# A change to a kernel

A Trainium2 kernel in raw Bass. Each change is traced through the code before it is run; then its result is given, and at the end why.

## The inputs

From the reference program:

~~~python
D_MODEL = 1024
BATCH = 1
SEQ = 512
DEPTH = 2
CHUNK = 64
N_MIXERS = 2
N_MLSTM = (DEPTH + 1) // 2
N_DIFF = DEPTH // 2
M_HEADS = 4
M_DK = D_MODEL // M_HEADS
M_DV = D_MODEL // M_HEADS
M_CONV = 4
M_IN_COLS = 2 * M_HEADS * M_DK + 2 * M_HEADS * M_DV + 2 * M_HEADS
D_HEADS = 8
D_HD = D_MODEL // (2 * D_HEADS)
D_VD = 2 * D_HD
D_IN_COLS = 3 * D_HEADS * D_VD
Q_BLOCK = 128
REL_BUCKETS = 32
REL_MAX_DIST = 128
D_FF = 2816
FFN_CONV = 3
LN_EPS = 1e-5
DEEPNORM_ALPHA = (2.0 * DEPTH) ** 0.25
DEEPNORM_BETA = (8.0 * DEPTH) ** -0.25
CTX_LEN = 256
GRID_W = 64
HEAD_DIM = 64
N_HEADS = D_MODEL // HEAD_DIM
CONV_CH = D_MODEL // 2
FOURIER_CH = D_MODEL // 2
FOURIER_GROUP = 64
CONV_WIDTH = 3
WIN_ROWS = 8
WIN_COLS = 16
D_FF_2 = 4 * D_MODEL
N_MOD = 6
EPS = 1e-6
_drawn_inputs = setup_inputs
def setup_inputs(seed=0):
    out = dict(first_inputs(seed))
    for name, value in second_inputs(seed + 1).items():
        if name != "x":
            out[name + "_2"] = value
    return out
def setup_inputs(seed=0):
    import zlib
    import numpy as np
    out = dict(_drawn_inputs(seed))
    spreads = {}
    factors = {'m_conv_b': 8.0,
     'm_norm_g': 8.0,
     'd_norm_g': 8.0,
     'f_conv_b': 5.436,
     'ctx_2': 24.464,
     'norm_mix_g_2': 5.683,
     'norm_mlp_g_2': 37.688,
     'na_q_g_2': 200.0,
     'na_k_g_2': 200.0,
     'na_rpb_2': 200.0,
     'c_ctx_2': 8.0,
     'na_w_qkv_2': 8.0,
     'na_w_out_2': 8.0}
    for name, (base, spread) in spreads.items():
        noise = np.random.default_rng([zlib.crc32(name.encode()), seed]).standard_normal(out[name].shape)
        drawn = base * np.exp(spread * noise) if base else spread * noise
        out[name] = __import__('jax').numpy.asarray(drawn.astype(out[name].dtype))
    for name, factor in factors.items():
        out[name] = (out[name] * factor).astype(out[name].dtype)
    return out
~~~

## The kernel

This version passes the check below. Parts that the changes do not touch are left out, as marked.

~~~python
from contextlib import ExitStack
import numpy as np
import concourse.bass as bass
from concourse import mybir
F32 = mybir.dt.float32
F32R = mybir.dt.float32r
ALU = mybir.AluOpType
ACT = mybir.ActivationFunctionType
AX = mybir.AxisListType.X
ds = bass.ds
P = 128
D = 1024
KT = D // P
T = 512
C = 256
TC = T + C
FF = 2816
FT = FF // P
# ... lines 19 to 29 left out
NA_STRIP0 = (128, 64, 64, 0)
# ... lines 31 to 70 stand in the diff
    add("na_q", 8, 3, "u", 48)
    add("na_k", 8, 3, "u", 48, ctx=True)
# ... lines 73 to 84 stand in the diff
        at[name] = (n, n + width)
# ... lines 86 to 91 stand in the diff
    def __init__(self, engine, semaphore):
        self.engine, self.semaphore, self.count, self.offset = engine, semaphore, 0, 0
    def link(self, instruction):
        instruction.then_inc(self.semaphore, 1)
        self.count += 1
        self.engine.wait_ge(self.semaphore, self.offset + self.count)
    def enter(self, i, per):
        self.start, self.per, self.offset = self.count, per, i * per
    def leave(self, rounds):
        assert self.count - self.start == self.per, (self.count - self.start, self.per)
        self.count, self.offset = self.start + rounds * self.per, 0
# ... lines 103 to 108 stand in the diff
        if steps:
            steps.enter(0, per)
        body(0)
        if steps:
            steps.leave(1)
        first = 1
    if n > first:
        with engine.Fori(first, n) as i:
            if steps:
                steps.enter(i - first if first else i, per)
            body(i)
            if steps:
                steps.leave(n - first)
def build(nc, a, out, stage=8):
    with ExitStack() as stack:
        sem_made = {}
        def S(name):
            if name not in sem_made:
                sem_made[name] = stack.enter_context(nc.semaphore(name))
            return sem_made[name]
        KB = 1024
        base = (nc.sbuf_base + 511) // 512 * 512
        A_X = base
        A_CT = A_X + 16 * KB
        A_B = A_CT + 8 * KB
        A_Y = A_B + 48 * KB
        A_U = A_Y + 24 * KB
        A_W = A_U + 48 * KB
        A_RAW = A_W + 32 * KB
        A_ADA = A_RAW + 8 * KB
        A_T = A_ADA + 8 * KB
        A_C = A_T + 6 * KB
        def at(name, shape, offset, dtype=F32):
            return nc.alloc_sbuf_tensor_at(name, [P] + shape, dtype, offset=offset)
        XT = at("XT", [KT, T], A_X)
        CT = at("CT", [KT, C], A_CT)
        Hh = at("Hh", [KT, TC], A_B, F32R)
        Hl = at("Hl", [KT, TC], A_B + 24 * KB, F32R)
        Y = at("Y", [KT, TC], A_Y)
        Yx = at("Yx", [KT, T], A_Y)
        TG = at("TG", [2, T], A_Y + 16 * KB)
        TA2 = at("TA2", [2, T], A_Y + 20 * KB)
        Uh = at("Uh", [KT, TC], A_U, F32R)
        Ul = at("Ul", [KT, TC], A_U + 24 * KB, F32R)
        ZS = at("ZS", [TC], A_U)
# ... lines 154 to 160 stand in the diff
        SQ = at("SQ", [KT, T], A_B)
# ... lines 162 to 164 left out
        IDENT = at("IDENT", [P], o); o += 512
        MEAN = at("MEAN", [P], o); o += 512
# ... lines 167 to 174 stand in the diff
        COLS = at("COLS", [32], o); o += 128
# ... lines 176 to 178 left out
        SM = at("SM", [64], o); o += 256
        assert o <= nc.sbuf_usable_end, (o, nc.sbuf_usable_end)
        QK = at("QK", [16, T], A_B)
        VX = at("VX", [4, MH, DK + 2], A_B + 32 * KB)
        OS = at("OS", [KT, T], A_B + 49 * KB)
        GW = at("GW", [KT, P], A_B)
        GWh = at("GWh", [KT, P], A_B + 4 * KB, F32R)
        GWl = at("GWl", [KT, P], A_B + 8 * KB, F32R)
        GR = at("GR", [8, T], A_B + 32 * KB)
        GM = at("GM", [3, T], A_B + 65 * KB)
# ... lines 189 to 193 left out
        VD = at("VD", [4, D], A_B + 32 * KB)
# ... lines 195 to 211 left out
        QN = at("QN", [KT, T], A_CT)
        VN = at("VN", [9, D], A_B + 8 * KB)
        KN = at("KN", [KT, TC], A_B + 44 * KB)
# ... lines 215 to 218 left out
        NST = at("NST", [2, 384], A_U + 28 * KB)
# ... lines 220 to 226 stand in the diff
        block = stack.enter_context(nc.Block())
        phases = [p for p in PHASES]
        stop = {1: ("res", 0), 2: ("down", 0), 3: ("res", 1), 4: ("down", 1), 5: ("res2", 2), 6: ("down", 2),
                7: ("res2", 3), 8: ("down", 3)}[stage]
        last = max(n for n, p in enumerate(phases) if (p["kind"], p["layer"]) == stop)
        phases = phases[:last + 1]
        njobs = phases[-1]["j0"] + phases[-1]["n"]
        E_READY = {"u": "u_ready", "h": "h_ready", "o": "o_ready"}
        def peeled(p):
            return p["j0"] == 0 or (p["seen"] == 0 and p["kind"] in ("v", "up", "na_v"))
        def first(p, kind, layer):
            return p["kind"] == kind and p["layer"] == layer and not (p.get("group") or 0)
# ... lines 239 to 258 left out
        D_J_END = next(p["j0"] for p in PHASES if first(p, "res", 1))
# ... lines 260 to 288 stand in the diff
        def norm_pool(pool, p):
# ... lines 290 to 292 left out
                ins = pool.tensor_scalar(XT[:, t], XT[:, t], prm("ln_g", 8 * idx + t), prm("ln_b", 8 * idx + t),
                                         ALU.mult, ALU.add)
# ... lines 295 to 297 left out
        def _(pool):
# ... lines 299 to 319 left out
            for n, p in enumerate(phases):
                def body(i, p=p):
                    for u in range(4):
                        lo(i * 4 + (p["j0"] + u), u, u % 2)
# ... lines 324 to 329 left out
                if p["n"] > 4:
                    with pool.Fori(1, p["n"] // 4) as i:
                        body(i)
# ... lines 333 to 338 stand in the diff
                at_least(act, S("act_ss"), 4 * h + i - 1)
# ... lines 340 to 396 left out
        def after_act(act, p, ln_act, rms_act, steps):
# ... lines 398 to 400 left out
                return
# ... lines 402 to 407 stand in the diff
                        act.activation(UF[:, t, T:TC], CT[:, t], ACT.Square).then_inc(S("sq0"), 1)
# ... lines 409 to 412 left out
        def _(act):
            steps = Steps(act, S("act_step"))
            def round_hi(j, u):
                at_least(act, S("pe_job"), j - 3)
                act.wait_ge(S(f"raw_land{u % 2}"), (j // 2 * 16 + 16) if isinstance(j, int) else 0)
                act.activation(WH[:, u], RAW[:, u % 2], ACT.Copy).then_inc(S("hi_done"), 1)
            def round_next(i, p, u):
# ... lines 420 to 425 left out
# ... lines 426 to 436 stand in the diff
            for t in range(KT):
# ... lines 438 to 443 stand in the diff
            def ln_act(p, idx):
                k = idx
                for t in range(KT):
                    act.wait_ge(S("centred"), 8 * k + t + 1)
                    act.activation(SQ[:, t], XT[:, t], ACT.Square).then_inc(S("squared"), 1)
# ... lines 449 to 459 left out
            def rms_act(k, ctx):
# ... lines 461 to 466 left out
                for t in range(KT):
                    act.wait_ge(S("rms_normed"), 8 * k + t + 1)
                    for dst in (Uh, UF):
                        ins = act.activation(dst[:, t, 0:T], UF[:, t, 0:T], ACT.Identity, bias=B2[:, t, 0:1], scale=G2[:, t, 0:1])
                        if ctx:
                            ins = act.activation(dst[:, t, T:TC], UF[:, t, T:TC], ACT.Identity, bias=B2[:, t, 1:2],
                                                 scale=G2[:, t, 1:2])
                    ins.then_inc(S("uf_done"), 1)
            def epilogue(i, p, u):
                kind = p["kind"]
# ... lines 477 to 483 stand in the diff
                elif kind in ("v", "na_v"):
                    act.wait_ge(S("pe_job"), j + 1)
                    at_least(act, S("v_turned" + kind), jj - 1)
                    if kind == "v":
                        act.activation(TT[:, u % 2, 0:T], bank[:], ACT.Copy).then_inc(S("bank_read"), 1)
# ... lines 489 to 492 left out
                elif kind == "gate_o":
                    act.wait_ge(S("pe_job"), j + 1)
                    act.activation(flat(OS[:, ds(jl, 1)]), bank[:], ACT.Sigmoid).then_inc(S("bank_read"), 1)
                elif kind == "qkcopy":
# ... lines 497 to 509 stand in the diff
                    at_least(act, S("h_ready"), i * 4 + (p["hbase"] + u - 1))
# ... lines 511 to 545 left out
                elif kind in ("na_q", "na_k"):
# ... lines 547 to 552 left out
                    ins.then_inc(S("bank_read"), 1)
# ... lines 554 to 559 stand in the diff
                    act.wait_ge(S("pe_job"), p["j0"])
                    act.dma_start(SEL[:], a["sel"]).then_inc(S("sel_land"), 16)
                    act.wait_ge(S("gate_cols"), 1)
                    act.activation(FLOOR[:], COLS[:, 16:32], ACT.Exp, scale=-1.0).then_inc(S("floor"), 1)
# ... lines 564 to 623 left out
                def body(i, p=p):
                    for u in range(4):
                        round_next(i, p, u)
                        epilogue(i, p, u)
                n_rounds = p["n"] // 4
                if n == len(phases) - 1:
# ... lines 630 to 636 stand in the diff
# ... lines 637 to 713 left out
        def fourier_pe(pe):
            pe.wait_ge(S("bank_read"), F_J_END)
            pe.wait_ge(S("dft_land"), 48)
            for it in range(12):
# ... lines 718 to 725 stand in the diff
# ... lines 726 to 737 left out
        def neighbourhood_pe(pe):
# ... lines 739 to 786 left out
# ... lines 787 to 813 stand in the diff
                j = i * 4 + (p["j0"] + u)
                jj = i * 4 + (p["seen"] + u)
                pe.wait_ge(S("bank_read"), j + 1)
                if kind == "v":
                    at_least(pe, S("v_out"), jj - 1)
                    for b in range(4):
                        mm = pe.transpose(BANK[5 + u % 2][:, b * P:(b + 1) * P], TT[:, u % 2, b * P:(b + 1) * P], IDENT[:])
                else:
                    at_least(pe, S("vn_out"), 3 * jj)
                    starts = NA_VTILES + (T, T + P)
                    for b, s0 in enumerate(starts):
                        mm = pe.transpose(BANK[5 + b // 4][:, (b % 4) * P:(b % 4 + 1) * P], TT[:, u % 2, s0:s0 + P], IDENT[:])
                mm.then_inc(S("v_turned" + kind), 1)
            def stream(i, p):
# ... lines 828 to 851 stand in the diff
# ... lines 852 to 855 left out
            def rms_pe(k, ctx):
                pe.wait_ge(S("zsq_sum"), k)
                mm = pe.matmul(BANK[5][:], MEAN[:], ZS[:, 0:T], start=True, stop=True)
                if ctx:
                    mm = pe.matmul(BANK[6][:, 0:C], MEAN[:], ZS[:, T:TC], start=True, stop=True)
# ... lines 861 to 870 stand in the diff
# ... lines 871 to 873 left out
                if first(p, "res2", 2):
# ... lines 875 to 881 stand in the diff
                    if what[1] == 3 and p is not phases[-1]:
# ... lines 883 to 890 left out
        def _(dve):
# ... lines 892 to 904 stand in the diff
                g, b = (PRM[:, COL[n][0] + 8 * idx:COL[n][0] + 8 * idx + 8].rearrange("p (t a) -> p t a", a=1) for n in ("ln_g", "ln_b"))
# ... lines 906 to 908 left out
                link(dve.tensor_tensor(G2[:, :, 0:1], G2[:, :, 1:2], g, ALU.mult))
# ... lines 910 to 920 stand in the diff
                    dve.wait_ge(S("uf_done"), 8 * fill + t + 1)
# ... lines 922 to 928 stand in the diff
            dve.tensor_copy(B2[:, :, 0:1], mod(0, 0)).then_inc(S("g2_done"), 1)
# ... lines 930 to 937 stand in the diff
# ... lines 938 to 942 left out
# ... lines 943 to 951 stand in the diff
                    if back < taps - 1:
                        link(ins)
                ins.then_inc(S("bank_read"), 1)
# ... lines 955 to 975 left out
            def epilogue(i, p, u):
                kind = p["kind"]
                j = i * 4 + (p["j0"] + u)
# ... lines 979 to 990 stand in the diff
                    if p["layer"] == 0:
                        head, half = i * 2 + u // 2, u % 2
                        dst = VX[:, :, ds(head, 1), half * P:(half + 1) * P].rearrange("p b a n -> p b (a n)")
# ... lines 994 to 996 left out
                elif kind == "na_v":
                    dve.wait_ge(S("v_turnedna_v"), jj + 1)
                    for q in range(3):
                        n = 4 if q < 2 else 1
# ... lines 1001 to 1022 stand in the diff
# ... lines 1023 to 1039 left out
                    dve.sem_inc(S("bank_read"), 1)
# ... lines 1041 to 1068 left out
                elif kind == "ab":
# ... lines 1070 to 1073 left out
                        dve.tensor_tensor(APR[:, T + 2:T + 2 + C], AXT[:, T:TC], cbank[:, 0:C], ALU.mult).then_inc(S("bank_read"), 1)
# ... lines 1075 to 1082 left out
                    elif u == 2:
# ... lines 1084 to 1092 left out
                        dve.sem_inc(S("ab_lo"), 1)
# ... lines 1094 to 1107 stand in the diff
                dve.sem_inc(S("z_sum"), 1)
# ... lines 1109 to 1129 left out
            def rms(k, layer, vec, idx, ctx):
# ... lines 1131 to 1138 left out
                for t in range(KT):
# ... lines 1140 to 1143 left out
                    if t >= 1:
# ... lines 1145 to 1153 stand in the diff
                        n = 4 * h + i
                        dve.wait_ge(S("m_av"), n + 1)
                        bank = BANK[4 + i % 2]
# ... lines 1157 to 1317 left out
            for n, p in enumerate(phases):
                if first(p, "res", 0):
                    mlstm_dve()
                if first(p, "res", 1):
# ... lines 1322 to 1327 stand in the diff
                    fourier_dve()
                if first(p, "res2", 3):
                    neighbourhood_dve()
                if p["j0"] and p["kind"] in ("qk", "up", "mlp_up", "down", "res", "res2"):
                    dve.wait_ge(S("bank_read"), p["j0"])
                if p["kind"] in ("res", "res2") or (p["kind"] == "down" and p["last"]):
# ... lines 1334 to 1343 stand in the diff
                    ln(p, what[1], None)
# ... lines 1345 to 1361 left out
def feature_columns(v):
    return v.reshape(-1, P).T
def jobs(w, row_tiles, col_tiles):
    k, n = w.shape
    blocks = w.reshape(k // P, P, n // P, P)
    out = np.zeros((len(col_tiles), P, KT, P), w.dtype)
    for i, c in enumerate(col_tiles):
        out[i, :, :len(row_tiles)] = blocks[row_tiles, :, c].transpose(1, 0, 2)
    return out
# ... lines 1371 to 1375 left out
def layout(i):
# ... lines 1377 to 1380 left out
    every = list(range(KT))
    m_in = i["m_w_in"][0]
    st = [jobs(m_in[:, :4096], every, range(32)), jobs(i["m_w_out"][0], every, range(KT))]
    def ffn(l):
        for g in range(3):
            tiles = list(range(8 * g, min(8 * g + 8, FT)))
            st.append(jobs(i["f_w_up"][l], every, [c for t in tiles for c in (t, FT + t)]))
            st.append(jobs(i["f_w_down"][l], tiles, range(KT)))
# ... lines 1389 to 1398 left out
    st += [jobs(i["na_w_qkv_2"][0], every, range(24)), jobs(i["na_w_out_2"][0], every, range(KT))]
# ... lines 1400 to 1406 stand in the diff
    a["gw"] = gw.transpose(1, 0, 2)
# ... lines 1408 to 1415 stand in the diff
    put("ln_b", feature_columns(i["ln_b"].reshape(-1)))
# ... lines 1417 to 1455 left out
    for m, b in enumerate((0, 1, 3)):
        wq = 16 * b + w
        kc = NA_KEY0[b] // ROWS + np.arange(256) // ROWS
        lo = np.clip(wq - WIN // 2, 0, GRID - WIN)
        mask[:, m] = np.where((kc[None] >= lo[:, None]) & (kc[None] < lo[:, None] + WIN), 0.0, MASKED)
    a["nmask"] = mask
    return {k: np.ascontiguousarray(v) for k, v in a.items()}
STAGE = 8
def kernel(**inputs):
    import concourse.bacc as _bacc
    from concourse.bass_utils import run_bass_kernel_spmd as _run
# ... lines 1467 to 1473 left out
    xt = r.results[0]["out_xt"]
    return np.ascontiguousarray(xt.transpose(1, 0, 2).reshape(D, T).T)[None]
~~~

## The check

Each version is built for the chip and then run in the instruction-level simulator with its race detector on. The run must end, and the outputs must be finite and agree with the reference within bounds. A version can fail by a data race, a semaphore race, a deadlock, NaN or inf, wrong values, a read of memory that it has not written, or a refusal by the build. The simulator fills memory that was never written with NaN and refuses most reads of bytes that still belong to an earlier tile.

## Change 1, to the kernel above

~~~diff
--- before.py
+++ after.py
@@ -31,40 +31,39 @@
 NA_MASK = (0, 1, 1, 2)
 NA_VTILES = (0, 64, 128, 192, 256, 320, 384)
 def plan():
-    phases, j0, kinds = [], 0, {}
+    phases, j0, kinds, adas = [], 0, {}, [16]
     def add(kind, n, layer, src, fill, nk=KT, ctx=False, ada=None, **more):
         nonlocal j0
         phases.append(dict(kind=kind, n=n, layer=layer, src=src, fill=fill, nk=nk, ctx=ctx, ada=ada,
                            j0=j0, seen=kinds.get(kind, 0), **more))
         j0 += n
         kinds[kind] = kinds.get(kind, 0) + n
-        return ada + n if ada is not None else None
+        if ada is not None:
+            assert ada == adas[-1]
+            adas.append(ada + n)
     add("qk", 16, 0, "u", 0, ada=16)
     add("v", 8, 0, "u", 0, ada=32)
     add("gate_o", 8, 0, "u", 0, ada=40)
-    add("res", 8, 0, "o", 0, gate=2)
-    def ffn(layer, u_fill, h_fill):
-        a = 48 * (layer + 1)
+    add("res", 8, 0, "o", 0, gate=2, ada=48)
+    def ffn(layer, u_fill, h_fill, ada):
         for g in range(3):
             tiles = min(KT, FT - g * KT)
-            a2 = add("up", 2 * tiles, layer, "u", u_fill, ada=a if g < 2 else None, group=g)
-            a = add("down", KT, layer, "h", h_fill, nk=tiles, ada=a2, group=g, last=g == 2, gate=5)
+            up_ada, down_ada = ada[2 * g:2 * g + 2]
+            add("up", 2 * tiles, layer, "u", u_fill, ada=up_ada, group=g)
+            add("down", KT, layer, "h", h_fill, nk=tiles, ada=down_ada, group=g, last=g == 2, gate=5)
             h_fill += tiles
         return h_fill
-    h = ffn(0, 8, 0)
-    add("qkcopy", 16, 1, "u", 16)
-    add("v", 8, 1, "u", 16)
-    add("res", 8, 1, "o", 8, gate=2)
-    h = ffn(1, 24, h)
+    h = ffn(0, 8, 0, (56, 72, 80, 96, None, 104))
+    add("qkcopy", 16, 1, "u", 16, ada=112)
+    add("v", 8, 1, "u", 16, ada=128)
+    add("res", 8, 1, "o", 8, gate=2, ada=136)
+    h = ffn(1, 24, h, (144, 160, 168, 184, None, None))
     add("ab", 16, 2, "u", 32, ctx=True)
     add("res2", 8, 2, "o", 16, ctx=True, gate=2)
     def mlp(layer, u_fill, h_fill, ctx):
-        a = 48 * (layer + 1) if layer == 2 else None
         for g in range(MLP_GROUPS):
-            if g == 3:
-                a = None
-            a = add("mlp_up", KT, layer, "u", u_fill, ctx=ctx, ada=a, group=g)
-            a = add("down", KT, layer, "h", h_fill, ctx=ctx, ada=a, group=g, last=g == 3, gate=5)
+            add("mlp_up", KT, layer, "u", u_fill, ctx=ctx, group=g)
+            add("down", KT, layer, "h", h_fill, ctx=ctx, group=g, last=g == 3, gate=5)
             h_fill += KT
         return h_fill
     h = mlp(2, 40, h, True)
@@ -73,12 +72,13 @@
     add("na_v", 8, 3, "u", 48, ctx=True)
     add("res2", 8, 3, "o", 24, gate=2)
     mlp(3, 56, h, False)
+    assert adas[-1] == NADA
     return phases, j0
+NADA = 4 * 48
 PHASES, NJ = plan()
-NADA = 4 * 48
 def columns():
     at, n = {}, 0
-    for name, width in (("cvec", KT * 4), ("bada", 2 * NADA), ("ln_g", 4 * KT), ("ln_b", 4 * KT),
+    for name, width in (("bada", 2 * NADA), ("ln_g", 4 * KT), ("ln_b", 4 * KT),
                         ("mconv_w", 16 * 4), ("mconv_b", 16), ("mnorm_g", KT), ("dnorm_g", KT),
                         ("fconv_w", 2 * 3 * 2 * FT), ("fconv_b", 2 * 2 * FT), ("rms_g", 4 * KT),
                         ("abconv_w", 3 * 4), ("qg", 1), ("kg", 1), ("gate_b", 1), ("eps5", 1), ("eps6", 1)):
@@ -86,6 +86,8 @@
         n += width
     return at, n
 COL, NPRM = columns()
+def ada_width(a):
+    return 2 if 96 <= a < 160 else 1
 def flat(ap):
     return ap.rearrange("p a n -> p (a n)")
 class Steps:
@@ -103,6 +105,8 @@
 def at_least(engine, semaphore, value):
     if not (isinstance(value, int) and value <= 0):
         engine.wait_ge(semaphore, value)
+def is_first(i):
+    return isinstance(i, int) and i == 0
 def rounds(engine, n, body, peel=False, steps=None, per=0):
     first = 0
     if peel:
@@ -154,7 +158,9 @@
         WH = at("WH", [4, KT, P], A_W, F32R)
         WL = at("WL", [4, KT, P], A_W + 16 * KB, F32R)
         RAW = at("RAW", [2, KT, P], A_RAW)
-        ADA = at("ADA", [2, KT, P], A_ADA)
+        ADA = at("ADA", [2, D], A_ADA)
+        ADA0 = at("ADA0", [8, D], A_B + 16 * KB)
+        CB = at("CB", [2, D], A_CT)
         TT = at("TT", [2, TC], A_T)
         RS = at("RS", [TC], A_T)
         UF = at("UF", [KT, TC], A_Y)
@@ -167,8 +173,8 @@
         HALF = at("HALF", [P], o); o += 512
         TRI = at("TRI", [P], o); o += 512
         PRM = at("PRM", [NPRM], o); o += (4 * NPRM + 31) // 32 * 32
-        MOD = at("MOD", [2 * 48, 2], o); o += 768
-        CV = at("CV", [KT, 4], o); o += 128
+        MOD = at("MOD", [NADA, 2], o); o += 8 * NADA
+        AD = at("AD", [4, 2], o); o += 32
         G2 = at("G2", [KT, 2], o); o += 64
         B2 = at("B2", [KT, 2], o); o += 64
         GATE = at("GATE", [KT, 2], o); o += 64
@@ -220,7 +226,15 @@
         NBM = at("NBM", [2, 3, 256], A_U + 31 * KB)
         NMK = at("NMK", [3, 256], A_U + 37 * KB)
         NSQ = at("NSQ", [TC], A_U + 40 * KB)
-        BANK = [stack.enter_context(nc.psum_tensor(f"bank{b}", [P, T], F32)) for b in range(8)]
+        BANK = [stack.enter_context(nc.psum_tensor(f"bank{b}", [P, T], F32)) for b in range(2)]
+        JUNK = stack.enter_context(nc.psum_tensor("junk", [P, 2 * T], F32))
+        BANK += [JUNK[:, 0:T], JUNK[:, T:2 * T]]
+        BANK += [stack.enter_context(nc.psum_tensor(f"bank{b}", [P, T], F32)) for b in range(4, 8)]
+        def banks_of(p):
+            return (0, 1, 4, 7) if p["layer"] < 2 else (0, 1)
+        def bank_of(p, u):
+            b = banks_of(p)
+            return BANK[b[u % len(b)]]
         def prm(name, i=0, n=1):
             c = COL[name][0]
             return PRM[:, ds(c + i, n)]
@@ -260,29 +274,45 @@
         F_J_END = next(p["j0"] for p in PHASES if first(p, "res2", 2))
         @block.sync
         def _(sp):
-            sp.dma_start(PRM[:], a["prm"]).then_inc(S("prm_land"), 16)
-            sp.dma_start(XT[:], a["xt"]).then_inc(S("x_land"), 16)
+            sp.dma_start(CB[:, 0], a["cb"][0]).then_inc(S("cb_land"), 16)
             def load_raw(j, s):
                 at_least(sp, S("lo_done"), j - 1)
                 sp.dma_start(RAW[:, s], a["wst"][ds(j, 1)].rearrange("a p k n -> (a p) k n"))\
                     .then_inc(S(f"raw_land{s}"), 16)
             def load_ada(j, s):
                 at_least(sp, S("ada_done"), j - 1)
-                sp.dma_start(ADA[:, s], a["ast"][ds(j, 1)].rearrange("a p k n -> (a p) k n"))\
-                    .then_inc(S(f"ada_land{s}"), 16)
+                sp.dma_start(ADA[:, s], a["ast"][ds(j, 1)].rearrange("a p n -> (a p) n")).then_inc(S(f"ada_land{s}"), 16)
             for j in range(16):
-                load_ada(j, j % 2)
+                at_least(sp, S("ada_done"), j - 7)
+                sp.dma_start(ADA0[:, j % 8], a["ast"][j]).then_inc(S(f"ada_begin{j % 8}"), 16)
+                if j == 1:
+                    sp.dma_start(PRM[:], a["prm"]).then_inc(S("prm_land"), 16)
                 if j == 3:
-                    for n, (dst, name) in enumerate(((IDENT, "ident"), (MEAN, "mean"), (HALF, "half"), (TRI, "tri"),
-                                                     (GW, "gw"), (CT, "ct"))):
-                        sp.dma_start(dst[:], a[name]).then_inc(S("const_land"), 16)
+                    sp.dma_start(GW[:], a["gw"]).then_inc(S("gw_land"), 16)
+                if j == 7:
+                    sp.dma_start(XT[:], a["xt"]).then_inc(S("x_land"), 16)
+                if j in (10, 12):
+                    load_raw(j // 2 - 5, j // 2 - 5)
+            for dst, name in ((IDENT, "ident"), (MEAN, "mean"), (HALF, "half"), (TRI, "tri")):
+                sp.dma_start(dst[:], a[name]).then_inc(S("const_land"), 16)
+            pending = None
             for n, p in enumerate(phases):
-                def body(i, p=p):
+                def body(i, p=p, ada_before=None):
                     for u in range(4):
-                        load_raw(i * 4 + (p["j0"] + u), u % 2)
-                        if p["ada"] is not None:
-                            load_ada(i * 4 + (p["ada"] + u), u % 2)
-                rounds(sp, p["n"] // 4, body, peel=peeled(p))
+                        if not (p["j0"] == 0 and is_first(i) and u < 2):
+                            load_raw(i * 4 + (p["j0"] + u), u % 2)
+                        if ada_before is not None:
+                            load_ada(ada_before + u, u % 2)
+                        elif not is_first(i) and p["ada"] is not None:
+                            load_ada(i * 4 + (p["ada"] - 4 + u), u % 2)
+                body(0, ada_before=pending)
+                if p["n"] > 4:
+                    with sp.Fori(1, p["n"] // 4) as i:
+                        body(i)
+                pending = p["ada"] + p["n"] - 4 if p["ada"] is not None else None
+            if pending is not None:
+                for u in range(4):
+                    load_ada(pending + u, u % 2)
             sp.wait_ge(S("x_final"), KT)
             sp.dma_start(out, XT[:]).then_inc(S("out_land"), 16)
             sp.wait_ge(S("out_land"), 16)
@@ -333,6 +363,23 @@
                 before = p
             if norm_after(before) and norm_after(before)[0] == "ln" and norm_after(before)[1] < 3:
                 norm_pool(pool, before)
+        def ffn_gelu(act, j, half):
+            act.wait_ge(S("bank_read"), j + 1)
+            act.activation(TG[:, half], TG[:, half], ACT.Gelu).then_inc(S("gelu_done"), 1)
+        def ffn_hi(act, tile, pair, half):
+            act.wait_ge(S("ffn_prod"), pair + 1)
+            act.activation(flat(Hh[:, ds(tile, 1), 0:T]), TA2[:, half], ACT.Copy).then_inc(S("h_hi"), 1)
+        def ffn_prod(dve, pair, half):
+            dve.wait_ge(S("gelu_done"), pair + 1)
+            dve.tensor_tensor(TA2[:, half], TA2[:, half], TG[:, half], ALU.mult).then_inc(S("ffn_prod"), 1)
+        def ffn_lo(dve, tile, pair, half):
+            dve.wait_ge(S("h_hi"), pair + 1)
+            dve.tensor_tensor(flat(Hl[:, ds(tile, 1), 0:T]), TA2[:, half], flat(Hh[:, ds(tile, 1), 0:T]).bitcast(F32),
+                              ALU.subtract).then_inc(S("h_ready"), 1)
+        def ffn_conv(p, i, u):
+            c0, b0 = COL["fconv_w"][0] + 3 * 2 * FT * p["layer"], COL["fconv_b"][0] + 2 * FT * p["layer"]
+            tile = 8 * p["group"] + u // 2 + FT * (u % 2)
+            return lambda tap: PRM[:, ds(i * 6 + (c0 + 3 * tile + tap), 1)], PRM[:, ds(i * 2 + (b0 + tile), 1)]
         def mlstm_squares(act, h):
             for i in range(4):
                 act.wait_ge(S("m_h"), 4 * h + i + 1)
@@ -402,6 +449,7 @@
             if what[0] == "ln":
                 ln_act(p, what[1])
                 if what[1] == 3 and not is_last:
+                    act.wait_ge(S("ct_land"), 16)
                     for t in range(KT):
                         act.wait_ge(S("x_done"), 8 * 3 + t + 1)
                         act.activation(UF[:, t, 0:T], XT[:, t], ACT.Square)
@@ -426,11 +474,11 @@
                 act.wait_ge(S("pe_job"), i * 4 + (c - 3))
                 act.wait_ge(S(f"raw_land{c % 2}"), i * 32 + (c // 2 * 16 + 16))
                 act.activation(WH[:, c % 4], RAW[:, c % 2], ACT.Copy).then_inc(S("hi_done"), 1)
-            act.wait_ge(S("prm_land"), 16)
-            act.activation(CV[:], PRM[:, COL["cvec"][0]:COL["cvec"][1]], ACT.Silu).then_inc(S("cv_done"), 1)
-            act.wait_ge(S("const_land"), 16 * 6)
+            act.wait_ge(S("cb_land"), 16)
+            act.activation(CB[:, 0], CB[:, 0], ACT.Silu).then_inc(S("cb_ready"), 1)
+            act.wait_ge(S("gw_land"), 16)
             act.activation(GWh[:], GW[:], ACT.Copy).then_inc(S("gate_hi"), 1)
-            for j in range(3):
+            for j in range(2):
                 round_hi(j, j)
             act.wait_ge(S("x_land"), 16)
             act.wait_ge(S("g2_done"), 1)
@@ -438,6 +486,7 @@
                 act.activation(Uh[:, t, 0:T], XT[:, t], ACT.Identity, bias=B2[:, t, 0:1], scale=G2[:, t, 0:1])
                 act.activation(UF[:, t, 0:T], XT[:, t], ACT.Identity, bias=B2[:, t, 0:1], scale=G2[:, t, 0:1])\
                     .then_inc(S("uf_done"), 1)
+            round_hi(2, 2)
             act.wait_ge(S("gate_abs"), 1)
             steps.link(act.activation(GR[0:4, 2], GR[0:4, 1], ACT.Exp))
             act.activation(GR[0:4, 3], GR[0:4, 2], ACT.Ln, bias=1.0).then_inc(S("gate_ln"), 1)
@@ -477,7 +526,7 @@
                 j = i * 4 + (p["j0"] + u)
                 jj = i * 4 + (p["seen"] + u)
                 jl = i * 4 + u
-                bank, cbank = BANK[u % 2], BANK[2 + u % 2]
+                bank, cbank = bank_of(p, u), BANK[2 + u % 2]
                 if kind == "qk":
                     act.wait_ge(S("bank_read"), j + 1)
                     act.activation(flat(QK[:, ds(jl, 1)]), TT[:, u % 2, 0:T], ACT.Silu).then_inc(S("silu_done"), 1)
@@ -497,13 +546,17 @@
                     act.wait_ge(S("pe_job"), j + 1)
                     act.activation(flat(QD[:, ds(jl, 1)]), bank[:], ACT.Copy).then_inc(S("bank_read"), 1)
                 elif kind == "up":
-                    half = u // 2
-                    if u % 2:
-                        act.wait_ge(S("bank_read"), j + 1)
-                        act.activation(TG[:, half], TG[:, half], ACT.Gelu).then_inc(S("gelu_done"), 1)
-                        tile = i * 2 + half
-                        act.wait_ge(S("ffn_prod"), i * 2 + (p["seen"] // 2 + half + 1))
-                        act.activation(flat(Hh[:, ds(tile, 1), 0:T]), TA2[:, half], ACT.Copy).then_inc(S("h_hi"), 1)
+                    half, pair = u // 2, i * 2 + (p["seen"] // 2 + u // 2)
+                    act.wait_ge(S("pe_job"), j + 1)
+                    at_least(act, S("h_ready"), pair - 1)
+                    w, b = ffn_conv(p, i, u)
+                    act.activation((TG if u % 2 else TA2)[:, half], bank[:], ACT.Identity, bias=b, scale=w(2))\
+                        .then_inc(S("tap_done"), 1)
+                    if not (is_first(i) and half == 0):
+                        if u % 2 == 0:
+                            ffn_gelu(act, j - 1, (half - 1) % 2)
+                        else:
+                            ffn_hi(act, i * 2 + (half - 1), pair - 1, (half - 1) % 2)
                 elif kind == "mlp_up":
                     w = TC if p["ctx"] else T
                     act.wait_ge(S("pe_job"), j + 1)
@@ -554,6 +607,16 @@
             for n, p in enumerate(phases):
                 if p["kind"] in ("v", "gate_o", "qkcopy", "down", "ab", "na_q", "na_k", "na_v"):
                     act.wait_ge(S("bank_read"), p["j0"])
+                if p["ada"] == 96:
+                    act.wait_ge(S("ada_done"), 96)
+                    for w in range(2):
+                        act.dma_start(CB[:, w], a["cb"][1 + w]).then_inc(S("cb_land"), 16)
+                    act.wait_ge(S("cb_land"), 48)
+                    for w in range(2):
+                        act.activation(CB[:, w], CB[:, w], ACT.Silu).then_inc(S("cb_ready"), 1)
+                if p["kind"] == "down" and p["layer"] == 1 and p["last"]:
+                    act.wait_ge(S("ada_done"), NADA)
+                    act.dma_start(CT[:], a["ct"]).then_inc(S("ct_land"), 16)
                 if first(p, "v", 0):
                     act.wait_ge(S("silu_done"), 16)
                 if first(p, "res", 0):
@@ -630,7 +693,10 @@
                     rounds(act, n_rounds - 1, body)
                     body(n_rounds - 1)
                 else:
-                    rounds(act, n_rounds, body, peel=peeled(p))
+                    rounds(act, n_rounds, body, peel=peeled(p) or p["kind"] == "up")
+                if p["kind"] == "up":
+                    ffn_gelu(act, p["j0"] + p["n"] - 1, 1)
+                    ffn_hi(act, p["n"] // 2 - 1, (p["seen"] + p["n"]) // 2 - 1, 1)
                 after_act(act, p, ln_act, rms_act, steps)
         def turn_out(pe, src, count, ready, done, banks, free):
             for t in range(KT):
@@ -718,8 +784,6 @@
                 i_, half = divmod(it, 2)
                 if it >= 4:
                     pe.wait_ge(S("f_g_act" if it % 2 == 0 else "f_g_dve"), (it - 4) // 2 + 1)
-                elif it == 0:
-                    pe.wait_ge(S("ada_evac"), 36)
                 for q in range(2):
                     mm = pe.matmul(BANK[4 + it % 4][:, q * 256:(q + 1) * 256], FTT[:, 2 * half + q, i_ * P:(i_ + 1) * P],
                                    DCS[:], start=True, stop=True)
@@ -787,27 +851,11 @@
             turn_out(pe, ON, lambda t, b: 64, "n_o", "n_back", (4, 5, 6, 7), "o_lo_na")
         @block.tensor
         def _(pe):
-            def ada_job(aj, u, wait_evac):
-                pe.wait_ge(S(f"ada_land{u % 2}"), wait_evac[1])
-                if u == 0:
-                    at_least(pe, S("ada_evac"), wait_evac[0])
-                pair = 0 if wait_evac[2] < 2 else 2
-                for k in range(KT):
-                    mm = pe.matmul(BANK[4][:, 2 * u:2 * u + 2], ADA[:, u % 2, k], CV[:, k, pair:pair + 2],
-                                   start=k == 0, stop=k == KT - 1)
-                mm.then_inc(S("ada_done"), 1)
-            def ada_group(i, a0, u):
-                layer = a0 // 48
-                ada_job(None, u, (i + (a0 // 4), i * 32 + (16 * ((a0 + u) // 2) + 16), layer))
-            pe.wait_ge(S("cv_done"), 1)
-            for g in range(4):
-                for u in range(4):
-                    ada_group(g, 0, u)
             pe.wait_ge(S("gate_lo"), 1)
             for k in range(KT):
                 pe.wait_ge(S("u_ready"), k + 1)
                 for m, (w, x) in enumerate(((GWh, Uh), (GWh, Ul), (GWl, Uh))):
-                    mm = pe.matmul(BANK[7][:], w[:, k], x[:, k, 0:T], start=k == 0 and m == 0, stop=k == KT - 1 and m == 2)
+                    mm = pe.matmul(BANK[2][:], w[:, k], x[:, k, 0:T], start=k == 0 and m == 0, stop=k == KT - 1 and m == 2)
             mm.then_inc(S("gates_pe"), 1)
             def v_turn(i, p, u):
                 kind = p["kind"]
@@ -828,24 +876,20 @@
                 for u in range(4):
                     j = i * 4 + (p["j0"] + u)
                     pe.wait_ge(S("lo_done"), j + 1)
-                    at_least(pe, S("bank_read"), j - 1)
+                    at_least(pe, S("bank_read"), j + 1 - len(banks_of(p)))
                     ready = S(E_READY[p["src"]])
                     xh, xl = {"u": (Uh, Ul), "h": (Hh, Hl), "o": (OH2, OL2) if p["layer"] == 2 else (OH, OL)}[p["src"]]
                     for k in range(p["nk"]):
                         pe.wait_ge(ready, p["fill"] + k + 1)
                         st, en = k == 0, k == p["nk"] - 1
                         for m, (w, x) in enumerate(((WH, xh), (WH, xl), (WL, xh))):
-                            mm = pe.matmul(BANK[u % 2][:], w[:, u, k], x[:, k, 0:T], start=st and m == 0, stop=en and m == 2)
+                            mm = pe.matmul(bank_of(p, u)[:], w[:, u, k], x[:, k, 0:T], start=st and m == 0, stop=en and m == 2)
                             if p["ctx"]:
                                 mm = pe.matmul(BANK[2 + u % 2][:, 0:C], w[:, u, k], x[:, k, T:TC],
                                                start=st and m == 0, stop=en and m == 2)
                     mm.then_inc(S("pe_job"), 1)
-                    if p["ada"] is not None:
-                        ada_group(i, p["ada"], u)
-                    if p["kind"] in ("v", "na_v") and u >= 1:
+                    if p["kind"] in ("v", "na_v") and not (u == 0 and is_first(i)):
                         v_turn(i, p, u - 1)
-                if p["kind"] in ("v", "na_v"):
-                    v_turn(i, p, 3)
             def ln_pe(idx):
                 pe.wait_ge(S("z_sum"), idx + 1)
                 pe.matmul(BANK[5][:], MEAN[:], ZS[:, 0:T], start=True, stop=True).then_inc(S("mean_sum"), 1)
@@ -861,10 +905,11 @@
                 mm.then_inc(S("ms_sum"), 1)
             for n, p in enumerate(phases):
                 if first(p, "v", 0):
+                    pe.wait_ge(S("const_land"), 16 * 4)
                     pe.wait_ge(S("gate_rows"), 1)
                     for q in range(2):
                         for b in range(4):
-                            mm = pe.transpose(BANK[7][:, 16 * q + 4 * b:16 * q + 4 * b + 4], GM[0:4, 1 + q, b * P:(b + 1) * P],
+                            mm = pe.transpose(BANK[2][:, 16 * q + 4 * b:16 * q + 4 * b + 4], GM[0:4, 1 + q, b * P:(b + 1) * P],
                                               IDENT[0:4, 0:4])
                     mm.then_inc(S("gate_cols_pe"), 1)
                 if first(p, "res", 0):
@@ -875,7 +920,9 @@
                     fourier_pe(pe)
                 if first(p, "res2", 3):
                     neighbourhood_pe(pe)
-                rounds(pe, p["n"] // 4, lambda i, p=p: stream(i, p), peel=peeled(p))
+                rounds(pe, p["n"] // 4, lambda i, p=p: stream(i, p), peel=peeled(p) or p["kind"] in ("v", "na_v"))
+                if p["kind"] in ("v", "na_v"):
+                    v_turn(p["n"] // 4 - 1, p, 3)
                 what = norm_after(p)
                 if what and what[0] == "ln":
                     ln_pe(what[1])
@@ -892,13 +939,27 @@
             steps = Steps(dve, S("dve_step"))
             link = steps.link
             def mod(layer, vec, w=0, n=1):
-                m0 = (layer % 2) * 48 + vec * 8
+                m0 = layer * 48 + vec * 8
                 return MOD[:, m0:m0 + 8, w:w + n]
+            def ada_sum(i, a0, u, tile):
+                if u == 0:
+                    at_least(dve, S("ada_evac"), i + a0 // 4)
+                if ada_width(a0) == 2:
+                    dve.wait_ge(S("ada_done"), i * 4 + (a0 + u))
+                    dve.tensor_tensor_reduce(JUNK[:], tile, CB[:, 0], 1.0, 0.0, ALU.mult, ALU.add, AD[:, u, 0:1])
+                    dve.tensor_tensor_reduce(tile, tile, CB[:, 1], 1.0, 0.0, ALU.mult, ALU.add, AD[:, u, 1:2])\
+                        .then_inc(S("ada_done"), 1)
+                else:
+                    dve.tensor_tensor_reduce(tile, tile, CB[:, 0], 1.0, 0.0, ALU.mult, ALU.add, AD[:, u, 0:1])\
+                        .then_inc(S("ada_done"), 1)
+            def ada_job(i, a0, u):
+                dve.wait_ge(S(f"ada_land{u % 2}"), i * 32 + (16 * ((a0 - 16 + u) // 2) + 16))
+                ada_sum(i, a0, u, ADA[:, u % 2])
             def ada_out(i, a0):
-                m0 = a0 % 96
+                w = ada_width(a0)
                 dve.wait_ge(S("ada_done"), i * 4 + (a0 + 4))
-                dve.tensor_tensor(MOD[:, ds(i * 4 + m0, 4)], BANK[4][:, 0:8].rearrange("p (a b) -> p a b", b=2),
-                                  PRM[:, ds(i * 8 + (COL["bada"][0] + 2 * a0), 8)].rearrange("p (a b) -> p a b", b=2),
+                dve.tensor_tensor(MOD[:, ds(i * 4 + a0, 4), 0:w], AD[:, :, 0:w],
+                                  PRM[:, ds(i * 8 + (COL["bada"][0] + 2 * a0), 8)].rearrange("p (a b) -> p a b", b=2)[:, :, 0:w],
                                   ALU.add).then_inc(S("ada_evac"), 1)
             def ln_gains(layer, vec, idx):
                 dve.wait_ge(S("ada_evac"), 12 * (layer + 1))
@@ -910,11 +971,12 @@
             def rms_gains(layer, vec, idx):
                 dve.wait_ge(S("ada_evac"), 12 * (layer + 1))
                 c0 = COL["rms_g"][0] + 8 * idx
-                link(dve.tensor_scalar(G2[:], mod(layer, vec + 1, 0, 2), 1.0, None, ALU.add))
-                for w in range(2):
+                n = 1 if (layer, vec) == (3, 3) else 2
+                link(dve.tensor_scalar(G2[:, :, 0:n], mod(layer, vec + 1, 0, n), 1.0, None, ALU.add))
+                for w in range(n):
                     link(dve.tensor_tensor(G2[:, :, w:w + 1], G2[:, :, w:w + 1],
                                            PRM[:, c0:c0 + 8].rearrange("p (t a) -> p t a", a=1), ALU.mult))
-                link(dve.tensor_copy(B2[:], mod(layer, vec, 0, 2)))
+                link(dve.tensor_copy(B2[:, :, 0:n], mod(layer, vec, 0, n)))
             def u_lo(fill, ctx=False):
                 w = TC if ctx else T
                 for t in range(KT):
@@ -922,7 +984,12 @@
                     dve.tensor_tensor(Ul[:, t, 0:w], UF[:, t, 0:w], Uh[:, t, 0:w].bitcast(F32), ALU.subtract)\
                         .then_inc(S("u_ready"), 1)
             dve.wait_ge(S("prm_land"), 16)
+            dve.wait_ge(S("cb_ready"), 1)
             for g in range(4):
+                for u in range(4):
+                    j = 4 * g + u
+                    dve.wait_ge(S(f"ada_begin{j % 8}"), 16 * (j // 8 + 1))
+                    ada_sum(g, 0, u, ADA0[:, j % 8])
                 ada_out(g, 0)
             dve.wait_ge(S("ada_evac"), 4)
             link(dve.tensor_scalar(G2[:, :, 0:1], mod(0, 1), 1.0, None, ALU.add))
@@ -930,8 +997,8 @@
             u_lo(0)
             dve.wait_ge(S("gates_pe"), 1)
             gb = COL["gate_b"][0]
-            link(dve.tensor_scalar(GR[0:4, 0], BANK[7][0:4, :], PRM[0:4, gb:gb + 1], None, ALU.add))
-            link(dve.tensor_scalar(GR[0:4, 5], BANK[7][32:36, :], PRM[32:36, gb:gb + 1], None, ALU.add))
+            link(dve.tensor_scalar(GR[0:4, 0], BANK[2][0:4, :], PRM[0:4, gb:gb + 1], None, ALU.add))
+            link(dve.tensor_scalar(GR[0:4, 5], BANK[2][32:36, :], PRM[32:36, gb:gb + 1], None, ALU.add))
             dve.scalar_tensor_tensor(out=GR[0:4, 1], in0=GR[0:4, 5], scalar=-1.0, in1=GR[0:4, 5], op0=ALU.mult, op1=ALU.min)\
                 .then_inc(S("gate_abs"), 1)
             link(dve.tensor_scalar(GR[0:4, 4], GR[0:4, 5], 0.0, None, ALU.min))
@@ -943,9 +1010,9 @@
             dve.tensor_tensor(GM[0:4, 2], GR[0:4, 7], GM[0:4, 0], ALU.add).then_inc(S("gate_rows"), 1)
             dve.wait_ge(S("gate_rows"), 1)
             link(dve.memset(VX[:, :, :, DK:DK + 2], 1.0))
-            def conv(dst, bank, taps, weight, bias, j, final):
-                ops = []
-                link(dve.tensor_scalar(dst, bank[:], weight(taps - 1), bias, ALU.mult, ALU.add))
+            def conv(dst, bank, taps, weight, bias, begun=False):
+                if not begun:
+                    link(dve.tensor_scalar(dst, bank[:], weight(taps - 1), bias, ALU.mult, ALU.add))
                 for back in range(1, taps):
                     ins = dve.scalar_tensor_tensor(out=dst[:, back:T], in0=bank[:, 0:T - back], scalar=weight(taps - 1 - back),
                                                    in1=dst[:, back:T], op0=ALU.mult, op1=ALU.add)
@@ -979,12 +1046,12 @@
                 jj = i * 4 + (p["seen"] + u)
                 jl = i * 4 + u
                 w = TC if p["ctx"] else T
-                bank, cbank = BANK[u % 2], BANK[2 + u % 2]
+                bank, cbank = bank_of(p, u), BANK[2 + u % 2]
                 if kind == "qk":
                     dve.wait_ge(S("pe_job"), j + 1)
                     at_least(dve, S("silu_done"), jj - 1)
                     conv(TT[:, u % 2, 0:T], bank, 4, lambda k: PRM[:, ds(i * 16 + (COL["mconv_w"][0] + 4 * u + k), 1)],
-                         prm("mconv_b", jl), j, True)
+                         prm("mconv_b", jl))
                 elif kind == "v":
                     dve.wait_ge(S("v_turnedv"), jj + 1)
                     src = BANK[5 + u % 2][:].rearrange("p (b n) -> p b n", b=4)
@@ -1001,22 +1068,14 @@
                         dve.tensor_copy(VN[:, 4 * q:4 * q + n, ds(jl * P, P)],
                                         BANK[5 + q][:, 0:n * P].rearrange("p (b n) -> p b n", b=n)).then_inc(S("vn_out"), 1)
                 elif kind == "up":
-                    half = u // 2
-                    dve.wait_ge(S("pe_job"), j + 1)
-                    c0, b0 = COL["fconv_w"][0] + 3 * 2 * FT * p["layer"], COL["fconv_b"][0] + 2 * FT * p["layer"]
-                    tile0 = 8 * p["group"] + half + FT * (u % 2)
-                    dst = (TG if u % 2 else TA2)[:, half]
-                    if u % 2 == 0:
-                        at_least(dve, S("h_hi"), i * 2 + (p["seen"] // 2 + half - 1))
-                    conv(dst, bank, 3, lambda k: PRM[:, ds(i * 6 + (c0 + 3 * tile0 + k), 1)], PRM[:, ds(i * 2 + (b0 + tile0), 1)], j, True)
-                    if u % 2:
-                        pair = i * 2 + (p["seen"] // 2 + half)
-                        dve.wait_ge(S("gelu_done"), pair + 1)
-                        dve.tensor_tensor(TA2[:, half], TA2[:, half], TG[:, half], ALU.mult).then_inc(S("ffn_prod"), 1)
-                        dve.wait_ge(S("h_hi"), pair + 1)
-                        tile = i * 2 + half
-                        dve.tensor_tensor(flat(Hl[:, ds(tile, 1), 0:T]), TA2[:, half], flat(Hh[:, ds(tile, 1), 0:T]).bitcast(F32),
-                                          ALU.subtract).then_inc(S("h_ready"), 1)
+                    half, pair = u // 2, i * 2 + (p["seen"] // 2 + u // 2)
+                    dve.wait_ge(S("tap_done"), jj + 1)
+                    conv((TG if u % 2 else TA2)[:, half], bank, 3, *ffn_conv(p, i, u), begun=True)
+                    if not (is_first(i) and half == 0):
+                        if u % 2 == 0:
+                            ffn_prod(dve, pair - 1, (half - 1) % 2)
+                        else:
+                            ffn_lo(dve, i * 2 + (half - 1), pair - 1, (half - 1) % 2)
                 elif kind == "mlp_up":
                     dve.wait_ge(S("relu_done"), jj + 1)
                     ins = dve.scalar_tensor_tensor(out=TT[:, u % 2, 0:T], in0=bank[:], scalar=0.0, in1=TT[:, u % 2, 0:T],
@@ -1094,14 +1153,14 @@
                         dve.sem_inc(S("o_ready"), 1)
             def links(p):
                 kind = p["kind"]
-                return {"qk": 3 * 4, "up": 2 * 4, "res": 2 * 4, "res2": (3 if p["ctx"] else 2) * 4, "ab": 4 + 3,
+                return {"qk": 3 * 4, "up": 4, "res": 2 * 4, "res2": (3 if p["ctx"] else 2) * 4, "ab": 4 + 3,
                         "down": 0 if not p.get("last") else (3 * 4 if p["layer"] < 2 else (3 * 4 if p["layer"] == 2 else 4))}.get(kind, 0)
             def before_res(p):
                 dve.wait_ge(S("ada_evac"), 12 * (p["layer"] + 1))
                 if p["layer"] < 2 and (p["kind"] == "down" or p["layer"] == 1):
                     dve.wait_ge(S("x_done"), 8 * (2 * p["layer"] + (p["kind"] == "down")))
-                link(dve.tensor_scalar(GATE[:], MOD[:, (p["layer"] % 2) * 48 + p["gate"] * 8:(p["layer"] % 2) * 48 + p["gate"] * 8 + 8],
-                                       1.0 if p["layer"] < 2 else 0.0, None, ALU.add))
+                w = 2 if p["layer"] == 2 else 1
+                link(dve.tensor_scalar(GATE[:, :, 0:w], mod(p["layer"], p["gate"], 0, w), 1.0 if p["layer"] < 2 else 0.0, None, ALU.add))
                 link(dve.memset(ZS[:], 0.0))
             def ln(p, idx, nxt):
                 layer = p["layer"]
@@ -1145,9 +1204,6 @@
                         lo_one(4 + k, t - 1, ctx)
                 lo_one(4 + k, KT - 1, ctx)
             def mlstm_dve():
-                dve.wait_ge(S("gate_cols_pe"), 1)
-                link(dve.tensor_copy(COLS[:], BANK[7][:, 0:32]))
-                dve.sem_inc(S("gate_cols"), 1)
                 dve.wait_ge(S("floor"), 1)
                 def out_of(h):
                     for i in range(4):
@@ -1322,6 +1378,9 @@
                     dve.wait_ge(S("v_out"), 16)
                     dve.sem_inc(S("d_begin"), 1)
                     diff_dve()
+                if first(p, "v", 0):
+                    dve.wait_ge(S("gate_cols_pe"), 1)
+                    dve.tensor_copy(COLS[:], BANK[2][:, 0:32]).then_inc(S("gate_cols"), 1)
                 if first(p, "ab", 2):
                     link(dve.memset(APR[:], 0.0))
                 if first(p, "res2", 2):
@@ -1334,10 +1393,18 @@
                     before_res(p)
                 def body(i, p=p):
                     for u in range(4):
+                        if p["ada"] is not None:
+                            ada_job(i, p["ada"], u)
                         epilogue(i, p, u)
                     if p["ada"] is not None:
                         ada_out(i, p["ada"])
-                rounds(dve, p["n"] // 4, body, peel=peeled(p), steps=steps, per=links(p))
+                if p["ada"] == 96:
+                    dve.wait_ge(S("cb_ready"), 3)
+                rounds(dve, p["n"] // 4, body, peel=peeled(p) or p["kind"] == "up", steps=steps, per=links(p))
+                if p["kind"] == "up":
+                    pair = (p["seen"] + p["n"]) // 2 - 1
+                    ffn_prod(dve, pair, 1)
+                    ffn_lo(dve, p["n"] // 2 - 1, pair, 1)
                 what = norm_after(p)
                 is_last = p is phases[-1]
                 if what and what[0] == "ln":
@@ -1400,7 +1467,8 @@
     mlp(1)
     a["wst"] = np.concatenate(st)
     assert a["wst"].shape[0] == NJ
-    a["ast"] = np.concatenate([jobs(w, every, range(48)) for w in (*i["w_ada"], *i["ada_w_2"])])
+    a["ast"] = np.concatenate([w.T.reshape(48, P, D) for w in (*i["w_ada"], *i["ada_w_2"])])
+    a["cb"] = np.stack([np.broadcast_to(v.reshape(1, D), (P, D)) for v in (i["c"], i["c_2"], i["c_ctx_2"])])
     gw = np.zeros((KT, P, P), f)
     gw[:, :, 0:4] = m_in[:, 4096:4100].reshape(KT, P, 4)
     gw[:, :, 32:36] = m_in[:, 4100:4104].reshape(KT, P, 4)
@@ -1408,8 +1476,6 @@
     prm = np.zeros((P, NPRM), f)
     def put(name, v):
         prm[:, COL[name][0]:COL[name][1]] = v.reshape(P, -1)
-    c, c2, cc = (feature_columns(v) for v in (i["c"][0], i["c_2"][0], i["c_ctx_2"]))
-    put("cvec", np.stack([c, c, c2, cc], axis=2))
     bada = feature_columns(np.concatenate([*i["b_ada"], *i["ada_b_2"]]))
     put("bada", np.repeat(bada, 2, axis=1))
     put("ln_g", feature_columns(i["ln_g"].reshape(-1)))
~~~

### Trace

1. Hunks in order, no judgement.
   - `plan`: every `ada` start becomes explicit; `NADA` is 192; `cvec` is gone; `ada_width` is 2 for 96..159.
   - Memory: `ADA` is reshaped; `ADA0` is 32 KB at `A_B + 16 KB`; `CB` lies over `CT`; `MOD` has 192 entries; `AD` is new.
   - PSUM: `JUNK` is banks 2 and 3; `bank_of` gives 0, 1, 4, 7 for layers 0 and 1.
   - Sync: new prologue with `ada_begin0..7`, `gw_land`, `const_land` 64; ada loads lag by one round.
   - Act: silu on `CB`, late `CT` load, last conv tap of `up`, skewed `ffn_gelu` and `ffn_hi`.
   - PE: ada jobs are gone, gates move to bank 2, the window is four banks, `v_turn` is skewed.
   - DVE: ada by `tensor_tensor_reduce`, narrower `mod` reads, skewed `ffn_prod` and `ffn_lo`, `COLS` copied earlier.
   - Layout: `ast` is transposed, `cb` added.

2. Ada plan. 16+16=32, +8=40, +8=48, +8=56; ffn 0 gives 72, 80, 96, 104, then 112; qkcopy 128, v 136, res 144; ffn 1 gives 160, 168, 184, 192. Each start meets `assert ada == adas[-1]`, and the end meets `NADA`. Width changes fall at 96 and 160, both phase starts. Layer 3 needs two columns only for vectors 0 and 1, entries 144..159; `n = 1 if (layer, vec) == (3, 3) else 2` and `w = 2 if p["layer"] == 2 else 1` read nothing beyond what was written.

3. Prologue. Is an `ADA0` slot overwritten early? Load 8 waits `ada_done` 1, load 15 waits 8: each slot's previous user is counted. DVE waits `16 * (j // 8 + 1)` on eight separate semaphores. PRM, GW and XT are issued at j = 1, 3 and 7, before any wait on DVE, so DVE's `prm_land` and Act's `gw_land` cannot block the queue. `ADA0` overlays `GR` and `VX` (from 32 KB) and half of `QK` (16..32 KB). DVE writes `GR` only after `ada_evac` 4, hence after sixteen reductions, and `QK` follows a later `bank_read`. GW, GWh and GWl end at 12 KB. Bytes are ordered.

4. Dropped waits. Act no longer waits `prm_land`, yet reads conv weights from PRM. It waits `g2_done`, which DVE raises after `prm_land`. PE reads IDENT first at the gate transposes, now behind `const_land` 64, four loads. Pool's opening lines are left out; a wait there for `const_land` 96 cannot be excluded.

5. Steady ada loads. `ada_land` starts at job 16: a0=16, u=0 waits 16; i=1 waits 48, the third load of that slot. `load_ada(j)` waits `ada_done` j−1, the release of job j−2. Sync issues ada job m of a phase after raw job m+4. Can DVE's early `ada_job` close a cycle? Raw m+4 waits lo of m+2, hence hi of m+2, which Act does at job m−1 after its epilogue m−2. DVE has finished epilogue m−1 then. For m=2: raw 6 needs lo_done 5, hi 4, Act at u=1 after `bank_read` 1. That is satisfied.

6. The same at a phase end. For the last job of res 0, ada 55 follows raw j0'+3, so it needs lo of j0'+1. Hi of j0'+1 is prefetched at job n−2. Whether Pool runs `norm_pool` before its first body is in left-out lines. Act's prefetch at job n−1 already needs lo of j0' before the residual ends, so Pool's lo of j0' must precede the norm there. `pending = ada + n - 4` then feeds the next phase: 100..103 go into up group 2, whose own ada is None.

7. Replacing `CB`. Act waits `ada_done` 96 at down group 1; ada 95 needs raw j0'+3 and lo of j0'+1, both prefetched. The DMAs bring `cb_land` to 48; DVE waits `cb_ready` 3. `CT` is loaded after `ada_done` 192, and the squares wait `ct_land` 16. The overlay is closed.

8. `AD` and `JUNK`. For u=0 the wait is `ada_evac` ≥ i + a0//4, so the previous read of `AD` is done. In the wide form each step waits the earlier `ada_done` before rewriting `JUNK`. The output is fp32 to PSUM with both inputs in SBUF at partition 0, which is legal for VectorE. `[P, 1024]` spans two banks; the Trainium skill's PSUM page limits one bank per matmul, and does not forbid a wider VectorE write. Could PE touch banks 2 or 3 then? Layers 0 and 1 stream into 0, 1, 4, 7. For differential attention DVE raises `d_begin` after `ada_out`; whether its PE part waits on that is left out.

9. Four banks. Job j waits `bank_read` j−3, exactly the release of job j−4. Every phase length is a multiple of four, so u matches the bank. For kind `v`, `v_turn` uses 5 and 6. Banks 4 and 7 also serve mlstm: can its first matmul meet Act's sigmoid reading bank 7 in gate_o? The opening waits of its PE part are left out. On the far side, job u=0 of res waits all eight `o_ready` before u=2 touches bank 4. Gates in bank 2: DVE reads them before `gate_rows`, and the transposes wait for that.

10. Skewed `up`. u=0: Act writes `TA2[0]`, DVE adds two taps. u=1: `TG[0]` likewise. u=2: Act gelu waits `bank_read` j, DVE product waits `gelu_done` 1. u=3: `ffn_hi` waits `ffn_prod` 1, `ffn_lo` waits `h_hi` 1. Next trip, pair 2 waits `h_ready` 1 before rewriting `TA2[0]`; DVE raised it at u=3. In a Fori trip, half 0 gives tile `i*2 - 1` and half index 1, correct. The tail handles the last pair once, tile n//2−1. Each conv links once, so four per round, equal to `"up": 4`. `TA2` overlays UF; `pe_job` follows all `u_ready`.

11. Skewed `v_turn`. u=−1 gives `TT[1]` and bank 6, right for the previous u=3. With the two banks of na_v, job j+2 waits `bank_read` j+1, which Act supplies without the pending turn of j+1. No cycle appears.

12. Space. `MOD` adds 768, `AD` 32; PRM loses 128, `CV` 128: +544 bytes. The printed small tensors sum to 2048+3808+1536+32+192+128+256 = 8000, against about 10 KB left after 198 KB of regions. Remaining entries and the base are left out, so the total cannot be formed.

13. Layout. `w.T.reshape(48, P, D)` puts output feature 128a+p in partition p of tile a, matching `bada`. `cb` rows are c, c_2, c_ctx_2 in the order of `CB`.

14. No printed line yields a fault. The riskiest new access is the stream's use of banks 4 and 7, closed within streams by `at_least(pe, S("bank_read"), j + 1 - len(banks_of(p)))`; its border with mlstm rests on unseen waits. The forecast is a pass, with a race there as the main alternative, then a refusal for space.

Verdict before the run: it passes the check (chance of passing: 77 in 100).

### Result

The version passed the check.

## Why change 1 passed

A near version failed with a semaphore race:

~~~text
SemaphoreRace: The program ends on core 0 but no engine of the core is ordered after these semaphore increments. Wait for each on core 0 before the program ends (a plain Pool drain also waits for Pool's own DMAs):
  semaphore $172 ct_land: Activation (I-4003) (incremented it to 16)
~~~

From that version to this one:

~~~diff
--- before.py
+++ after.py
@@ -1527,5 +1527,5 @@
     a["nmask"] = mask
     return {k: np.ascontiguousarray(v) for k, v in a.items()}
-STAGE = 4
+STAGE = 8
 def kernel(**inputs):
     import concourse.bacc as _bacc
~~~

The copy most easily broken is the late reload of `CT`, whose bytes now hold `CB`. Act issues `act.dma_start(CT[:], a["ct"]).then_inc(S("ct_land"), 16)` after `act.wait_ge(S("ada_done"), NADA)`, so all 192 ada jobs have read `CB` first. The only printed wait on it is `act.wait_ge(S("ct_land"), 16)`, under `if what[1] == 3 and not is_last`.

With `STAGE = 8` the phase list runs past the last `down` of layer 1, `is_last` is false there, and the wait stands between the copy and the squares of `CT`. With `STAGE = 4`, `stop` is `("down", 1)`. The copy is still issued, but that phase is the last, so the wait is skipped. The message names this increment: `ct_land`, Activation, "incremented it to 16", with no engine ordered after it.

The deciding rule comes from the message: each such increment must be waited for before the program ends. The Trainium skill's DMA page adds that only the full 16 means the data has landed. In the near version no printed line reads `CT` after the copy, so the missing wait by itself likely changes no value; that version also stops after layer 1, and the message reports nothing about its output.

The other moves hold by printed counts: `ADA0` slots are released through `ada_done`, `AD` through `ada_evac`, and the four-bank window through `bank_read`.

The trace in hindsight. The forecast was right. Step 7 decided the case: it followed `CB` out and `CT` in through `ada_done` 192 and `ct_land` 16. It did not note that the wait depends on `not is_last`, the condition the near version exposes.

Recounted: the ada starts end at 192, load 15 waits 8, job j waits `bank_read` j−3, `"up": 4` matches four links, and the printed small tensors sum to 8000 bytes with growth of 544.

Steps 4, 6, 8, 9 and 12 rested partly on left-out lines. The pass settles in the simulator the doubts about Pool's constant wait, the order of `norm_pool`, `JUNK` beside differential attention and bank 7 beside mlstm, and in the build the one about space. It settles none of the ordering for a chip.

To carry over. When a DMA is moved under one phase condition and its wait sits under another, check every program ending the code allows, so that no ending issues the copy and skips the wait.
